# Second FFN opening rebuilt with tokens on the output partitions; transposes, input squares and weight look-ahead rescheduled

A Trainium2 kernel in Tile, reviewed for correctness before it was run.

## The reference

~~~python
import math
import jax, jax.numpy as jnp
from jax import lax
import numpy as np
D_MODEL = 1024
BATCH = 1
SEQ = 256
DEPTH = 1
D_MIX = D_MODEL
N_ATTN_HEADS = 8
ATTN_HEAD_DIM = 64
D_ATTN = N_ATTN_HEADS * ATTN_HEAD_DIM
D_POOL = D_MIX - D_ATTN
POOL_WINDOWS = (2, 4, 8, 16)
N_POOL_GROUPS = len(POOL_WINDOWS)
POOL_GROUP_DIM = D_POOL // N_POOL_GROUPS
D_IN = 3 * D_ATTN + D_POOL
MOBA_BLOCK = 256
MOBA_TOPK = 3
Q_CHUNK = 32
N_MEM = 256
XA_HEADS = 4
XA_HEAD_DIM = D_MODEL // XA_HEADS
D_FF = 2816
MACARON_WEIGHT = 0.5
RMS_EPS = 1e-6
kernel_name = "hybrid_moba_pool_macaron_block"
def rmsnorm(x, g):
    xf = x.astype(jnp.float32)
    r = lax.rsqrt(jnp.mean(xf * xf, axis=-1, keepdims=True) + RMS_EPS)
    return (xf * r).astype(x.dtype) * g
def swiglu(h, w_gate, w_up, w_down):
    return (jax.nn.silu(h @ w_gate) * (h @ w_up)) @ w_down
def alibi_slopes(n_heads):
    s = 2.0 ** (-8.0 * np.arange(1, n_heads + 1) / n_heads)
    return jnp.asarray(s, dtype=jnp.float32)
def moba_attention(q, k, v, slopes):
    B, H, S, dh = q.shape
    L = MOBA_BLOCK
    s_pad = ((S + L - 1) // L) * L
    pad = s_pad - S
    kp = jnp.pad(k, ((0, 0), (0, 0), (0, pad), (0, 0)))
    vp = jnp.pad(v, ((0, 0), (0, 0), (0, pad), (0, 0)))
    nb = s_pad // L
    n_sel = min(MOBA_TOPK, nb)
    kb = kp.reshape(B, H, nb, L, dh)
    vb = vp.reshape(B, H, nb, L, dh)
    k_mean = jnp.mean(kb, axis=3)
    qs = q * (dh ** -0.5)
    bi = jnp.arange(B)[:, None, None, None]
    hi = jnp.arange(H)[None, :, None, None]
    lpos = jnp.arange(L)
    slot = jnp.arange(n_sel)
    blk_ids = jnp.arange(nb)
    n_chunks = S // Q_CHUNK
    def chunk(c):
        start = c * Q_CHUNK
        qc = lax.dynamic_slice_in_dim(qs, start, Q_CHUNK, axis=2)
        qpos = start + jnp.arange(Q_CHUNK)
        qpos_f = qpos.astype(jnp.float32)
        own = start // L
        gate = jnp.einsum('bhqd,bhnd->bhqn', qc, k_mean).astype(jnp.float32)
        gate = jnp.where(blk_ids < own, gate, -jnp.inf)
        _, idx = lax.top_k(gate, n_sel)
        slot_ok = slot < own
        k_sel = kb[bi, hi, idx]
        v_sel = vb[bi, hi, idx]
        kpos_sel = (idx[..., None] * L + lpos).astype(jnp.float32)
        s_sel = (jnp.einsum('bhqd,bhqrld->bhqrl', qc, k_sel).astype(jnp.float32)
                 - slopes[:, None, None, None] * (qpos_f[:, None, None] - kpos_sel))
        s_sel = jnp.where(slot_ok[:, None], s_sel, -jnp.inf)
        k_own = lax.dynamic_index_in_dim(kb, own, axis=2, keepdims=False)
        v_own = lax.dynamic_index_in_dim(vb, own, axis=2, keepdims=False)
        kpos_own = own * L + lpos
        s_own = (jnp.einsum('bhqd,bhld->bhql', qc, k_own).astype(jnp.float32)
                 - slopes[:, None, None] * (qpos_f[:, None] - kpos_own.astype(jnp.float32)[None, :]))
        s_own = jnp.where(kpos_own[None, :] <= qpos[:, None], s_own, -jnp.inf)
        scores = jnp.concatenate([s_sel.reshape(B, H, Q_CHUNK, n_sel * L), s_own], axis=-1)
        p = jax.nn.softmax(scores, axis=-1)
        p_sel = p[..., :n_sel * L].reshape(B, H, Q_CHUNK, n_sel, L).astype(v.dtype)
        p_own = p[..., n_sel * L:].astype(v.dtype)
        return (jnp.einsum('bhqrl,bhqrld->bhqd', p_sel, v_sel)
                + jnp.einsum('bhql,bhld->bhqd', p_own, v_own))
    outs = lax.map(chunk, jnp.arange(n_chunks))
    return outs.transpose(1, 2, 0, 3, 4).reshape(B, H, S, dh)
def multiscale_pool(p, pool_w, pool_scale):
    B, S, C = p.shape
    pf = p.reshape(B, S, N_POOL_GROUPS, POOL_GROUP_DIM).astype(jnp.float32)
    cs = jnp.concatenate([jnp.zeros((B, 1, N_POOL_GROUPS, POOL_GROUP_DIM), jnp.float32),
                          lax.cumsum(pf, axis=1)], axis=1)
    t = jnp.arange(S)
    outs = []
    for g, w in enumerate(POOL_WINDOWS):
        lo = jnp.maximum(t + 1 - w, 0)
        cnt = (t + 1 - lo).astype(jnp.float32)
        mean = (cs[:, 1:, g] - cs[:, lo, g]) / cnt[None, :, None]
        outs.append(mean - pf[:, :, g])
    d = jnp.stack(outs, axis=2).astype(p.dtype)
    y = jnp.einsum('bsgc,gcd->bsgd', d, pool_w)
    return y.reshape(B, S, C) * pool_scale
def memory_cross_attention(h, mem_n, wq, wkv, wo):
    B, S, _ = h.shape
    M = mem_n.shape[1]
    q = (h @ wq).reshape(B, S, XA_HEADS, XA_HEAD_DIM)
    kv = mem_n @ wkv
    k = kv[..., :D_MODEL].reshape(B, M, XA_HEADS, XA_HEAD_DIM)
    v = kv[..., D_MODEL:].reshape(B, M, XA_HEADS, XA_HEAD_DIM)
    s = jnp.einsum('bshd,bmhd->bhsm', q, k).astype(jnp.float32) * (XA_HEAD_DIM ** -0.5)
    p = jax.nn.softmax(s, axis=-1).astype(v.dtype)
    o = jnp.einsum('bhsm,bmhd->bshd', p, v).reshape(B, S, XA_HEADS * XA_HEAD_DIM)
    return o @ wo
def setup_inputs(seed: int = 0) -> dict:
    key = jax.random.key(seed)
    ks = jax.random.split(key, 24)
    def nrm(k, shape, fan_in):
        return jax.random.normal(k, shape, jnp.float32) * fan_in ** -0.5
    def gain(k, shape):
        return 1.0 + 0.1 * jax.random.normal(k, shape, jnp.float32)
    L = DEPTH
    return {
        "x": jax.random.normal(ks[0], (BATCH, SEQ, D_MODEL), jnp.float32),
        "mem": jax.random.normal(ks[1], (BATCH, N_MEM, D_MODEL), jnp.float32),
        "ffn1_pre_g": gain(ks[2], (L, D_MODEL)),
        "ffn1_w_gate": nrm(ks[3], (L, D_MODEL, D_FF), D_MODEL),
        "ffn1_w_up": nrm(ks[4], (L, D_MODEL, D_FF), D_MODEL),
        "ffn1_w_down": nrm(ks[5], (L, D_FF, D_MODEL), D_FF),
        "ffn1_post_g": gain(ks[6], (L, D_MODEL)),
        "mix_pre_g": gain(ks[7], (L, D_MODEL)),
        "w_in": nrm(ks[8], (L, D_MODEL, D_IN), D_MODEL),
        "pool_w": nrm(ks[9], (L, N_POOL_GROUPS, POOL_GROUP_DIM, POOL_GROUP_DIM), POOL_GROUP_DIM),
        "pool_scale": gain(ks[10], (L, D_POOL)),
        "w_out": nrm(ks[11], (L, D_MIX, D_MODEL), D_MIX),
        "mix_post_g": gain(ks[12], (L, D_MODEL)),
        "xa_pre_g": gain(ks[13], (L, D_MODEL)),
        "mem_g": gain(ks[14], (L, D_MODEL)),
        "xa_wq": nrm(ks[15], (L, D_MODEL, XA_HEADS * XA_HEAD_DIM), D_MODEL),
        "xa_wkv": nrm(ks[16], (L, D_MODEL, 2 * XA_HEADS * XA_HEAD_DIM), D_MODEL),
        "xa_wo": nrm(ks[17], (L, XA_HEADS * XA_HEAD_DIM, D_MODEL), XA_HEADS * XA_HEAD_DIM),
        "xa_post_g": gain(ks[18], (L, D_MODEL)),
        "ffn2_pre_g": gain(ks[19], (L, D_MODEL)),
        "ffn2_w_gate": nrm(ks[20], (L, D_MODEL, D_FF), D_MODEL),
        "ffn2_w_up": nrm(ks[21], (L, D_MODEL, D_FF), D_MODEL),
        "ffn2_w_down": nrm(ks[22], (L, D_FF, D_MODEL), D_FF),
        "ffn2_post_g": gain(ks[23], (L, D_MODEL)),
    }
def reference(x, mem, ffn1_pre_g, ffn1_w_gate, ffn1_w_up, ffn1_w_down, ffn1_post_g,
              mix_pre_g, w_in, pool_w, pool_scale, w_out, mix_post_g,
              xa_pre_g, mem_g, xa_wq, xa_wkv, xa_wo, xa_post_g,
              ffn2_pre_g, ffn2_w_gate, ffn2_w_up, ffn2_w_down, ffn2_post_g):
    B, S, _ = x.shape
    slopes = alibi_slopes(N_ATTN_HEADS)
    for l in range(DEPTH):
        h = rmsnorm(x, ffn1_pre_g[l])
        f = swiglu(h, ffn1_w_gate[l], ffn1_w_up[l], ffn1_w_down[l])
        x = x + MACARON_WEIGHT * rmsnorm(f, ffn1_post_g[l])
        h = rmsnorm(x, mix_pre_g[l])
        proj = h @ w_in[l]
        q = proj[..., :D_ATTN]
        k = proj[..., D_ATTN:2 * D_ATTN]
        v = proj[..., 2 * D_ATTN:3 * D_ATTN]
        p_in = proj[..., 3 * D_ATTN:]
        to_heads = lambda t: t.reshape(B, S, N_ATTN_HEADS, ATTN_HEAD_DIM).transpose(0, 2, 1, 3)
        attn = moba_attention(to_heads(q), to_heads(k), to_heads(v), slopes)
        attn = attn.transpose(0, 2, 1, 3).reshape(B, S, D_ATTN)
        pool = multiscale_pool(p_in, pool_w[l], pool_scale[l])
        y = jnp.concatenate([attn, pool], axis=-1) @ w_out[l]
        x = x + rmsnorm(y, mix_post_g[l])
        h = rmsnorm(x, xa_pre_g[l])
        mem_n = rmsnorm(mem, mem_g[l])
        c = memory_cross_attention(h, mem_n, xa_wq[l], xa_wkv[l], xa_wo[l])
        x = x + rmsnorm(c, xa_post_g[l])
        h = rmsnorm(x, ffn2_pre_g[l])
        f = swiglu(h, ffn2_w_gate[l], ffn2_w_up[l], ffn2_w_down[l])
        x = x + MACARON_WEIGHT * rmsnorm(f, ffn2_post_g[l])
    return x
_drawn_inputs = setup_inputs
def setup_inputs(seed=0):
    import zlib
    import numpy as np
    out = dict(_drawn_inputs(seed))
    spreads = {}
    factors = {}
    for name, (base, spread) in spreads.items():
        noise = np.random.default_rng([zlib.crc32(name.encode()), seed]).standard_normal(out[name].shape)
        drawn = base * np.exp(spread * noise) if base else spread * noise
        out[name] = __import__('jax').numpy.asarray(drawn.astype(out[name].dtype))
    for name, factor in factors.items():
        out[name] = (out[name] * factor).astype(out[name].dtype)
    return out
~~~

## The kernel before

This version passed the check below.

Parts that the change does not touch are left out, as marked.

~~~python
import numpy as np
import concourse.bass as bass
import concourse.bacc as bacc
import concourse.tile as tile
from concourse import mybir
from concourse.bass_utils import run_bass_kernel_spmd
F32 = mybir.dt.float32
F32R = mybir.dt.float32r
AF = mybir.ActivationFunctionType
ALU = mybir.AluOpType
AX = mybir.AxisListType
PSUM = bass.MemoryType.PSUM
P = 128
D = 1024
S = 256
ND = D // P
NF = 2816 // P
HEADS = 8
XH = 4
WINDOWS = (2, 4, 8, 16)
EPS = 1e-6
NEG = -1e30
PAD = 16
UNIT = 8
LEAD = 4
LATE = 3
LAG = 4
GAINS = ("ffn1_pre_g", "mix_pre_g", "xa_pre_g", "mem_g", "ffn2_pre_g", "pool_scale")
POSTS = ("ffn1_post_g", "mix_post_g", "xa_post_g", "ffn2_post_g")
class Program:
    def __init__(self):
        self.steps, self.tiles = [], []
    def add(self, run, tiles=()):
        self.steps.append(run)
        self.tiles.extend(tiles)
class Weights:
    def __init__(self, nc, pools, dram, tiles):
        self.nc, self.pools, self.dram = nc, pools, dram
        self.tiles = tiles
        self.n_units = len(tiles) // UNIT
        self.made, self.pos = 0, 0
        self.raw, self.split = {}, {}
        self.later = []
        self.pace = []
    def _load(self, u, n=2):
        if u >= self.n_units or u in self.raw:
            return
        n = min(n, self.n_units - u)
        t = self.pools["raw"].tile([P, 2, UNIT * P], F32, name="wraw")
        self.nc.sync.dma_start(t[:, :n, :], self.dram[u:u + n].rearrange("u p n -> p u n"))
        for i in range(n):
            self.raw[u + i] = t[:, i, :]
    def _make(self, u, engine=None):
        self._load(u)
        raw = self.raw[u]
        hi = self.pools["hi"].tile([P, UNIT * P], F32R, name="whi")
        lo = self.pools["lo"].tile([P, UNIT * P], F32R, name="wlo")
        eng = self.nc.gpsimd if engine == "pool" else self.nc.vector
        self.nc.scalar.copy(hi, raw)
        eng.tensor_tensor(lo, raw, hi.bitcast(F32), op=ALU.subtract)
# ... lines 61 to 63 left out
    def open_in_parts(self, n_units, load, split):
        h = UNIT * P // 2
        steps = []
        for u in range(n_units):
            if u % 2 == 0:
                pair = self.pools["raw"].tile([P, 2, UNIT * P], F32, name="wraw")
            raw = pair[:, u % 2, :]
            hi = self.pools["hi"].tile([P, UNIT * P], F32R, name="whi")
            lo = self.pools["lo"].tile([P, UNIT * P], F32R, name="wlo")
            for i in range(2):
                n = 2 if u == i == 0 else 1
                parts = [slice(i * h + j * h // n, i * h + (j + 1) * h // n) for j in range(n)]
                load(2 * u + i)
                for s in parts:
                    self.nc.sync.dma_start(raw[:, s], self.dram[u, :, s])
                steps.append((raw, hi, lo, parts))
            self.raw[u], self.split[u] = raw, (hi, lo)
        self.made = n_units
        self._load(n_units, 1)
        self._load(n_units + 1, 1)
        for c, (raw, hi, lo, parts) in enumerate(steps):
            hi_x, lo_x = split(c)
            hi_x()
            for s in parts:
                self.nc.scalar.copy(hi[:, s], raw[:, s])
            lo_x()
            for s in parts:
                self.nc.vector.tensor_tensor(lo[:, s], raw[:, s], hi[:, s].bitcast(F32), op=ALU.subtract)
    def defer(self, run):
        self.later.append(run)
    def flush(self):
        while self.later:
            self.later.pop(0)()
    def get(self, n=1):
        u, i = divmod(self.pos, UNIT)
        if i == 0:
            ahead, engine = self.pace.pop(0) if self.pace else (LEAD, None)
            while self.made <= min(u + ahead, self.n_units - 1):
                self._make(self.made, engine)
                self.made += 1
            now, self.later = self.later, []
            for run in now:
                run()
        self.pos += n
        assert i + n <= UNIT
        hi, lo = self.split[u]
        s = slice(i * P, (i + n) * P)
        return hi[:, s], lo[:, s]
def build(nc, io, tiles_only=False):
    pr = Program()
    st = {}
    def small(name="sm"):
        return st["psm"].tile([P, 512], F32, name=name, tag="sm")
    def accum():
        return st["pacc"].tile([P, 512], F32, name="acc")
    def tmp(shape, name, **kw):
        return st["tmp"].tile(shape, F32, name=name, **kw)
    def keep(shape, name):
        return st["keep"].tile(shape, F32, name=name)
    def xsplit():
        return st["xs"].tile([P, ND, 2 * S], F32R, name="xs")
# ... lines 125 to 131 left out
    def table(func):
        pr.add(lambda: st["tc"].keep_in_program_order(nc.scalar.preload_act_table(func)))
    def product(o, w, X, first, last):
        hi, lo = w
        nc.tensor.matmul(o, lo, X[:, :S], start=first, stop=False, skip_group_check=True)
        nc.tensor.matmul(o, hi, X[:, :S], start=False, stop=False, skip_group_check=True)
        nc.tensor.matmul(o, hi, X[:, S:], start=False, stop=last, skip_group_check=True)
    def halves(ps):
        return [ps[:, :S], ps[:, S:]]
    def split_hi(X, k, src, g):
        nc.scalar.activation(X[:, k, :S], src, AF.Copy, scale=g)
    def split_lo(X, k, src, g):
        nc.vector.scalar_tensor_tensor(X[:, k, S:], src, g, X[:, k, :S].bitcast(F32),
                                       op0=ALU.mult, op1=ALU.subtract)
    def split_plain(X, k, src, eng=nc and nc.vector):
        nc.scalar.copy(X[:, k, :S], src)
        eng.tensor_tensor(X[:, k, S:], src, X[:, k, :S].bitcast(F32), op=ALU.subtract)
    def chunk(name, X, nk, col, evac, alloc=accum):
        def run():
            ps = alloc()[:, :S]
            for k in range(nk):
                product(ps, st["w"].get(), st[X][:, k, :], k == 0, k == nk - 1)
            evac(ps)
        pr.add(run, [(name, k * P, col) for k in range(nk)])
    def pair(name, X, cols, done, between=None, alloc=accum):
        names = [name] * 2 if isinstance(name, str) else name
        box = []
# ... lines 159 to 167 left out
        for s in range(2):
            pr.add(half(s), [(names[s], k * P, cols[s]) for k in range(ND)])
            if between and not s:
                between()
    def group(name, X, cols, done, before=None, hi_first=False):
        def run():
            ps = [accum() for _ in range(2)]
            o = [h for p in ps for h in halves(p)]
            def by_lo(ws, k, first):
                for i, (hi, lo) in enumerate(ws):
                    nc.tensor.matmul(o[i], lo, st[X][:, k, :S], start=first and i % 2 == 0,
                                     stop=k == ND - 1 and hi_first, skip_group_check=True)
            def by_hi(ws, k, first):
                for i, (hi, lo) in enumerate(ws):
                    nc.tensor.matmul(o[i], hi, st[X][:, k, :S], start=first and i % 2 == 0,
                                     stop=False, skip_group_check=True)
                    nc.tensor.matmul(o[i], hi, st[X][:, k, S:], start=False,
                                     stop=k == ND - 1 and not hi_first, skip_group_check=True)
            steps = (by_hi, by_lo) if hi_first else (by_lo, by_hi)
            for k in range(ND):
                if before:
                    before(k)
                ws = [st["w"].get() for _ in cols]
                for i, by in enumerate(steps):
                    by(ws, k, k == i == 0)
            done(ps)
        names = [name] * len(cols) if isinstance(name, str) else name
        pr.add(run, [(n, k * P, c) for k in range(ND) for n, c in zip(names, cols)])
    def rows(name, X, c0, done):
        box = []
        def step(q):
            def run():
                if q == 0:
                    box.extend([accum(), accum()])
                for k in (2 * q, 2 * q + 1):
                    hi, lo = st["w"].get(4)
                    for t in range(2):
                        a = st[X][:, k, t * P:(t + 1) * P]
                        b = st[X][:, k, S + t * P:S + (t + 1) * P]
                        nc.tensor.matmul(box[t], a, hi, start=k == 0, stop=False)
                        nc.tensor.matmul(box[t], a, lo, start=False, stop=False)
                        nc.tensor.matmul(box[t], b, hi, start=False, stop=k == ND - 1)
                if q == 3:
                    done(box)
            return run
        return [(step(q), [(name, k * P, c0 + c * P) for k in (2 * q, 2 * q + 1) for c in range(4)])
                for q in range(4)]
    def sums_root(sums, name):
        s = tmp([P, 2], "rs")
        nc.vector.tensor_reduce(s, sums, axis=AX.X, op=ALU.add)
        inverse_root(s, name)
    def inverse_root(sums, name):
        s = tmp([P, 2], "rt")
        nc.scalar.activation(s, sums, AF.Sqrt, bias=st["eps"], scale=1.0 / D)
        r = st["r" + name] = keep([P, 2], "rc" + name)
        nc.vector.reciprocal(r, s)
    def rms_spread(name):
        pb = small("pb")
        r = st["r" + name]
        for t in range(2):
            nc.tensor.matmul(pb[:, t * P:(t + 1) * P], r[:, t:t + 1].to_broadcast([P, P]), st["ident"],
                             start=True, stop=True)
        return pb
    def row_product(X, acc, k, first, last, t, d, w):
        a = X[:, k, t * P:(t + 1) * P]
        b = X[:, k, S + t * P:S + (t + 1) * P]
        hi, lo = w[0][:, d], w[1][:, d]
        o = acc[t][d.start // 512]
        nc.tensor.matmul(o, a, hi, start=first, stop=False, skip_group_check=True)
        nc.tensor.matmul(o, a, lo, start=False, stop=False, skip_group_check=True)
        nc.tensor.matmul(o, b, hi, start=False, stop=last, skip_group_check=True)
    HALVES = [slice(0, 512), slice(512, 1024)]
    def row_acc():
        st["acc"] = [[accum() for _ in HALVES] for _ in range(2)]
    def row_step(X, k, first):
        w = st["w"].get(UNIT)
        for t in range(2):
            for d in HALVES:
                row_product(X, st["acc"], k, first, False, t, d, w)
    def row_sums(parts, ks, ws, t, factor, later=None):
        ys = st["ys"]
        s = tmp([P, 8], "fs")
        last = len(HALVES) - 1
        for i, d in enumerate(HALVES):
            for j, (k, w) in enumerate(zip(ks, ws)):
                row_product(parts(k), st["acc"], 0, False, j == len(ks) - 1, t, d, w)
            a = st["acc"][t][i]
            q = tmp([P, 512], "q")
            nc.scalar.activation(q, a, AF.Square, accum_out=s[:, i:i + 1])
            def scaled(a=a, d=d):
                nc.vector.scalar_tensor_tensor(ys[:, t, d], a, factor, st["post"][:, d], op0=ALU.mult, op1=ALU.mult)
            if i == last and later is not None:
                later.append(scaled)
            else:
                scaled()
            if i == 0:
                nc.vector.tensor_scalar(s[:, 4:5], s[:, 0:1], 1.0 / D, EPS, op0=ALU.mult, op1=ALU.add)
        return s, last
    def row_root(sums):
        s, last = sums
        nc.scalar.activation(s[:, 5:6], s[:, last:last + 1], AF.Sqrt, bias=s[:, 4:5], scale=1.0 / D)
        nc.vector.reciprocal(s[:, 6:7], s[:, 5:6])
        return s[:, 6:7]
    def quarter(i):
        return slice(i * S, (i + 1) * S)
    def row_add(t, d, r):
        x = st["xt"][:, t, d]
        nc.vector.scalar_tensor_tensor(x, st["ys"][:, t, d], r, x, op0=ALU.mult, op1=ALU.add)
    def x_turn(t, chunks, alloc):
        ps = alloc()
        for i, c in enumerate(chunks):
            nc.tensor.transpose(ps[:, i * P:(i + 1) * P], st["xt"][:, t, c * P:(c + 1) * P], st["ident"])
            st["turned", t, c] = ps[:, i * P:(i + 1) * P]
    def x_root():
        sums_root(st["xsum"], "x")
    def x_spread():
        pb = rms_spread("x")
        rB = st["rBx"] = keep([P, S], "rBx")
        nc.scalar.copy(rB, pb[:, :S])
    def post_load(i):
        st["post"] = keep([P, D], "post")
        sp(st["post"], io["post"][i:i + 1, :].to_broadcast([P, D]))
    def row_end(parts, ks, weights, factor, nxt, pre, fillers):
        box = {}
        def x_hi(t, c):
            nc.scalar.activation(st[nxt][:, c, t * P:(t + 1) * P], st["turned", t, c], AF.Copy, scale=gain(pre, c))
        def x_lo(t, c):
            X = st[nxt]
            nc.vector.scalar_tensor_tensor(X[:, c, S + t * P:S + (t + 1) * P], st["turned", t, c], gain(pre, c),
                                           X[:, c, t * P:(t + 1) * P].bitcast(F32), op0=ALU.mult, op1=ALU.subtract)
        def products():
            st["w"].pace = [(LEAD, None)] * (LATE - 1) + [(LEAD - 1, None)]
            ws = [st["w"].get(UNIT) for _ in ks]
            st["w"].flush()
            st["ys"] = keep([P, 2, D], "y")
            r = row_root(row_sums(parts, ks, ws, 0, factor))
            st[nxt] = xsplit()
            st["xsum"] = tmp([P, 2, 2], "xsum")
            for d in HALVES:
                row_add(0, d, r)
            box["later"] = []
            box["sums"] = row_sums(parts, ks, ws, 1, factor, box["later"])
            x_turn(0, range(4), small)
            x_turn(0, range(4, 8), small)
        def middle():
            r = box["r"] = row_root(box["sums"])
            if not fillers:
                x_hi(0, 0)
                row_add(1, slice(0, P), r)
                x_hi(0, 1)
                return
            for c in range(ND):
                x_hi(0, c)
            for i in range(2):
                row_add(1, quarter(i), r)
            box["later"][0]()
            for i in range(2, 4):
                row_add(1, quarter(i), r)
            for c in range(4):
                x_lo(0, c)
        def turned(i):
            def run():
                cs = range(4 * i, 4 * i + 4)
                x_turn(1, cs, accum)
                if i == 0:
                    for c in range(4, 8):
                        x_lo(0, c)
                for c in cs:
                    x_hi(1, c)
                    x_lo(1, c)
            return run
        def ahead():
            r = box["r"]
            x_turn(1, (0,), accum)
            row_add(1, slice(P, S), r)
            x_lo(0, 0)
            x_turn(1, (1,), accum)
            x_hi(1, 0)
            x_hi(1, 1)
            row_add(1, quarter(1), r)
            x_lo(1, 0)
            x_lo(0, 1)
            x_lo(1, 1)
            box["later"][0]()
        def before(j):
            if fillers and j == 1:
                k_flush()
            if j == 0 and not fillers:
                st["w"].pace = [(2, "dve"), (2, "pool"), (2, "dve"), (3, "dve"), (3, None), (3, None)]
            if j % 2 == 1 and j < 7 and not fillers:
                c = j + 1
                x_turn(1, (c, c + 1), accum)
                for k in (c, c + 1):
                    x_hi(0, k)
                    x_hi(1, k)
                if c < 6:
                    row_add(1, quarter(c // 2 + 1), box["r"])
                for k in (c, c + 1):
                    x_lo(0, k)
                    x_lo(1, k)
            if j in (2, 4, 6, 7):
                rows_square(st["xt"], st["xsum"], {2: 0, 4: 1, 6: 2, 7: 3}[j])
        pr.add(products, weights)
        pr.add(middle)
        for i, f in enumerate(fillers):
            pr.add(*f)
            pr.add(turned(i))
        if not fillers:
            pr.add(ahead)
        return before
    def start():
        X = st["xs_ffn1"] = xsplit()
        st["xf"] = keep([P, ND, S], "y")
        nc.scalar.dma_start(st["gain"], io["gain"])
        nc.gpsimd.memset(st["eps"], EPS)
        nc.gpsimd.memset(st["one"], 1.0)
        nc.scalar.preload_act_table(AF.Sqrt)
        nc.scalar.dma_start(st["xf"][:, 1:3, :], io["x"][:, 1:3, :])
        warm = tmp([P, S], "cmb")
        nc.vector.memset(warm, 0.0)
        ps = small("warm")
        for _ in range(8):
            nc.tensor.matmul(ps[:, :P], warm[:, :P], warm[:, :P], start=True, stop=True)
        def load(c):
            s = {0: slice(0, 1), 2: slice(3, 5), 4: slice(5, 8)}.get(c)
            if s:
                nc.sync.dma_start(st["xf"][:, s, :], io["x"][:, s, :])
        def split(c):
            g = gain("ffn1_pre_g", c)
            return lambda: split_hi(X, c, st["xf"][:, c, :], g), lambda: split_lo(X, c, st["xf"][:, c, :], g)
        st["w"].open_in_parts(ND // 2, load, split)
        nc.scalar.dma_start(st["const"][:, :P], io["const"][:, :P])
        st["xsq"] = tmp([P, 2, S], "q")
        for i in range(2):
            x = st["xf"][:, 4 * i:4 * i + 4, :]
            nc.scalar.activation(x, x, AF.Square)
            nc.vector.tensor_reduce(st["xsq"][:, i, :], x.rearrange("p c s -> p s c"), axis=AX.X, op=ALU.add)
        for g, w in enumerate(WINDOWS):
            nc.vector.tensor_scalar(st["half"][:, g:g + 1], gain("pool_scale", g), 1.0 / w, None, op0=ALU.mult)
    def sp(out, src):
        dma = nc.sync.dma_start(out, src)
        if not st["fixed"]:
            st["tc"].keep_in_program_order(dma)
    def rows_square(src, sums, i):
        t, half = divmod(i, 2)
        q = tmp([P, 512], "q")
        nc.scalar.activation(q, src[:, t, half * 512:(half + 1) * 512], AF.Square,
                             accum_out=sums[:, t, half:half + 1])
    def x_sums():
        ps = small("sums")
        for t in range(2):
            for i in range(2):
                nc.tensor.matmul(ps[:, t:t + 1], st["xsq"][:, i, t * P:(t + 1) * P], st["one"],
                                 start=i == 0, stop=i == 1)
        inverse_root(ps[:, :2], "x")
    def xt_load():
        sp(st["xt"], io["xt"])
    def mem_rows():
        m = st["m"] = keep([P, 2, D], "y")
        sp(m, io["memt"])
    def mem_squares():
        st["tc"].keep_in_program_order(nc.scalar.preload_act_table(AF.Sqrt))
        st["msum"] = tmp([P, 2, 2], "msum", bufs=1)
        for i in range(4):
            rows_square(st["m"], st["msum"], i)
        sums_root(st["msum"], "mem")
        st["tc"].keep_in_program_order(nc.scalar.preload_act_table(AF.Silu))
    def mem_spread():
        pb = rms_spread("mem")
# ... lines 437 to 444 left out
    def mem_chunk(c):
        if c == 0:
            st["xs_mem"] = xsplit()
        t = tmp([P, S], "cmb")
        nc.vector.scalar_tensor_tensor(t, st["m"][:, c, :], gain("mem_g", c), st["rBmem"],
                                       op0=ALU.mult, op1=ALU.mult)
        split_plain(st["xs_mem"], c, t)
    def ffn(n, X, before, aside, last):
        wg, wu, wd = (f"ffn{n}_w_{s}" for s in ("gate", "up", "down"))
        def gate_up(f, done):
            box = []
            def half(s):
                def run():
                    ps = (accum, small)[s]()
                    for k in range(ND):
                        hi, lo = st["w"].get()
                        x = st[X][:, k, :]
                        nc.tensor.matmul(ps[:, S:], lo, x[:, :S], start=k == 0, stop=False, skip_group_check=True)
                        nc.tensor.matmul(ps, hi, x, start=False, stop=k == ND - 1, skip_group_check=True)
                    if s == 0:
                        box.append(st["ffn"].tile([P, 2, S], F32, name="gu", bufs=6))
                    c = tmp([P, S], "cmb")
                    nc.scalar.copy(c, ps[:, S:])
                    nc.vector.tensor_tensor(box[0][:, s, :], ps[:, :S], c, op=ALU.add)
                    if s:
                        done(box[0])
                return run
            return [(half(s), [(w, k * P, f * P) for k in range(ND)]) for s, w in enumerate((wg, wu))]
        def finish(f, t):
            src = t
            if f < 2:
                t = st["ffn"].tile([P, 2, S], F32, name="gu", bufs=6)
                src = src.rearrange("p (i s) -> p i s", i=2)
            nc.vector.tensor_tensor(t, src, st["rBx"][:, None, :].to_broadcast([P, 2, S]), op=ALU.mult)
            def rest():
                nc.scalar.activation(t[:, 0, :], t[:, 0, :], AF.Silu)
                nc.vector.tensor_tensor(t[:, 0, :], t[:, 0, :], t[:, 1, :], op=ALU.mult)
                h = st["h", f] = st["ffn"].tile([P, 1, 2 * S], F32R, name="h", bufs=LAG + 4)
                split_plain(h, 0, t[:, 0, :])
            defer(rest)
        early = []
        first = 2 if n == 1 else 3
        def opened():
            x_spread()
            for f, t in enumerate(early):
                finish(f, t)
        def down(k):
            if k == 0:
                pr.add(row_acc)
            pr.add(lambda: row_step(st["h", k], 0, k == 0), [(wd, k * P, c * P) for c in range(ND)])
        group([wg, wu] * 2, X, [0, 0, P, P], early.extend, before=before, hi_first=n == 1)
        seam(False)
        for f in range(2, NF):
            gate, up = gate_up(f, early.append if f < first + 1 else lambda t, f=f: finish(f, t))
            pr.add(*gate)
            if f == first:
                side(x_sums if n == 1 else x_root)
            if f == first + 1:
                side(opened)
            pr.add(*up)
            for run in aside.get(f, ()):
                pr.add(run)
            for k in {2: [], 3: [], 4: [], 5: [0], 6: [1, 2], 7: [3]}.get(f, [f - LAG]):
                down(k)
        down(NF - LATE - 1)
        ks = list(range(NF - LATE, NF))
        side(lambda: st["w"].defer(roots_next))
        return last(lambda k: st["h", k], ks, [(wd, k * P, c * P) for k in ks for c in range(ND)])
    def roots_next():
        load = nc.scalar.preload_act_table(AF.Sqrt)
        if not st["fixed"]:
            st["tc"].keep_in_program_order(load)
    def last_rows(parts, ks, weights):
        def run():
            ws = [st["w"].get(UNIT) for _ in ks]
            st["w"].flush()
            ys = st["ys"] = keep([P, 2, D], "y")
            for t in range(2):
                r = row_root(row_sums(parts, ks, ws, t, 0.5))
                for i in range(4):
                    d = quarter(i)
                    o, x = ys[:, t, d], st["xt"][:, t, d]
                    if i == 3:
                        nc.scalar.activation(o, o, AF.Copy, scale=r)
                        nc.gpsimd.tensor_tensor(o, o, x, op=ALU.add)
                    else:
                        nc.vector.scalar_tensor_tensor(o, o, r, x, op0=ALU.mult, op1=ALU.add)
                for a, b in ((0, 256), (256, 512), (512, 1024)):
                    nc.sync.dma_start(io["out"][t * P:(t + 1) * P, a:b], ys[:, t, a:b])
        pr.add(run, weights)
    def self_scores(c, alloc):
        ps = [alloc(), alloc()]
        for lo, n, m in ((P, S, 0), (0, P, S)):
            for h in range(2):
                o = 64 * h
                q, k = st["qk"][o:o + 64, c, lo:lo + P], st["qk"][o:o + 64, 4 + c, :n]
                nc.tensor.matmul(ps[h][:, m:m + n], q, k, start=True, stop=True)
        for h in range(2):
            self_softmax(2 * c + h, ps[h])
    def self_softmax(h, ps):
        slope = 2.0 ** (-8.0 * (h + 1) / HEADS)
        s = st["ps"][:, h, :]
        nc.vector.scalar_tensor_tensor(s, ps[:, :3 * P], 0.125 / slope, st["bias"], op0=ALU.mult, op1=ALU.add)
        m = st["mid"].tile([P, 8], F32, name="mx", bufs=8)
        nc.vector.tensor_reduce(m[:, 0:1], s[:, :S], axis=AX.X, op=ALU.max)
        nc.vector.tensor_reduce(m[:, 1:2], s[:, S:], axis=AX.X, op=ALU.max)
        nc.vector.tensor_scalar(m[:, 2:4], m[:, 0:2], -slope, None, op0=ALU.mult)
        nc.scalar.activation(s[:, :S], s[:, :S], AF.Exp, bias=m[:, 2:3], scale=slope, accum_out=m[:, 4:5])
        nc.scalar.activation(s[:, S:], s[:, S:], AF.Exp, bias=m[:, 3:4], scale=slope, accum_out=m[:, 5:6])
        def finish():
            nc.vector.reciprocal(m[:, 6:8], m[:, 4:6])
            nc.vector.tensor_scalar(s[:, :S], s[:, :S], m[:, 6:7], None, op0=ALU.mult)
            nc.vector.tensor_scalar(s[:, S:], s[:, S:], m[:, 7:8], None, op0=ALU.mult)
        defer(finish)
    def self_turn(h, alloc=small):
        s = st["ps"][:, h, :]
        pt = alloc()
        nc.tensor.transpose(pt[:, :P], s[:, S:], st["ident"])
        nc.tensor.transpose(pt[:, P:S], s[:, :P], st["ident"])
        nc.tensor.transpose(pt[:, S:S + P], s[:, P:S], st["ident"])
        nc.scalar.copy(s, pt[:, :3 * P])
    def self_values(c, alloc):
# ... lines 567 to 574 left out
    def pool_in(g):
        def evac(ps):
            a = st["pin", g] = st["self"].tile([P, S + PAD], F32, name=f"pin{g}")
# ... lines 578 to 580 left out
    def pool_windows(g):
        W = S + PAD
        a = st["pin", g]
        aw = st["self"].tile([P, S], F32, name="aw", bufs=2)
# ... lines 585 to 587 left out
        while w < WINDOWS[g]:
            b = st["self"].tile([P, W], F32, name="win", bufs=2)
# ... lines 590 to 605 left out
    def xa_scores(h):
# ... lines 607 to 615 left out
        if h == 0:
            st["xps"] = st["mid"].tile([P, XH, 2, S], F32, name="ps")
        s = st["xps"][:, h]
        m = st["mid"].tile([P, 8], F32, name="mx", bufs=8)
        nc.vector.tensor_reduce(m[:, 0:2], ps.rearrange("p (t m) -> p t m", t=2), axis=AX.X, op=ALU.max)
        nc.vector.scalar_tensor_tensor(m[:, 2:4], m[:, 0:2], -1.0, st["rq"], op0=ALU.mult, op1=ALU.mult)
        for t in range(2):
            nc.scalar.activation(s[:, t, :], ps[:, t * S:(t + 1) * S], AF.Exp, bias=m[:, 2 + t:3 + t],
                                 scale=st["rq"][:, t:t + 1], accum_out=m[:, 4 + t:5 + t])
        def finish():
            nc.vector.reciprocal(m[:, 6:8], m[:, 4:6])
            for t in range(2):
                nc.vector.tensor_scalar(s[:, t, :], s[:, t, :], m[:, 6 + t:7 + t], None, op0=ALU.mult)
        defer(finish)
    def xa_turn(h):
# ... lines 631 to 636 left out
        X = st["xs_pt"][:, 2 * h:2 * h + 2, :]
# ... lines 638 to 640 left out
    def xa_values(h):
        X = st["xs_xao"]
# ... lines 643 to 691 left out
    def enter():
        st["xk"] = st["mid"].tile([P, ND, 2 * S], F32R, name="xk")
    def enter_self():
        st["qk"] = st["self"].tile([P, ND, S], F32, name="qk")
        st["v"] = st["self"].tile([P, 2, 512], F32, name="v")
    waiting = []
    def k_out(c):
        return lambda ps: waiting.append(lambda: split_pair(st["xk"], c, ps))
    def k_flush():
        while waiting:
            waiting.pop(0)()
    def collect(emit, *args, **kw):
# ... lines 704 to 710 left out
    K = [collect(pair, "xa_wkv", "xs_mem", [c * P, (c + 1) * P], k_out(c)) for c in range(0, ND, 2)]
    V = [s for half in range(2)
# ... lines 713 to 716 left out
    def fill_pair():
        for run in K.pop(0):
            pr.add(*run)
    def from_ffn1(parts, ks, weights):
        def to_mid():
            pass
# ... lines 723 to 741 left out
    def enter_mix():
        st["xs_mixo"] = xsplit()
        st["ps"] = st["mid"].tile([P, HEADS, 3 * P], F32, name="ps")
# ... lines 745 to 795 left out
    def enter_xa():
        for n in ("xvh", "xvl"):
            st[n] = st["xa"].tile([P, 2, D], F32R, name=n)
    pr.add(enter_xa)
    side(post_load, 2)
    group("xa_wq", "xs_xa", [c * P for c in range(4)], lambda ps: held.update(q=ps), before=run)
    seam(False)
    def xq_out():
        st["xs_q"] = xsplit()
        for i, ps in enumerate(held["q"]):
            split_pair(st["xs_q"], 2 * i, ps)
    def xq_root():
        x_root()
        rq = st["rq"] = keep([P, 2], "rq")
        nc.vector.tensor_scalar(rq, st["rx"], 1.0 / 16, None, op0=ALU.mult)
    side(xq_out)
    side(xq_root)
    table(AF.Exp)
    for c in (4, 6):
        pair("xa_wq", "xs_xa", [c * P, (c + 1) * P], lambda ps, c=c: split_pair(st["xs_q"], c, ps))
    k = K.pop(0)
    pr.add(*k[0])
# ... lines 818 to 838 left out
    table(AF.Sqrt)
    pr.add(lambda: st.update(xs_xao=xsplit()))
    for h in range(XH):
        side(xa_values, h)
    pr.add(row_acc)
    def wo(k):
        return [("xa_wo", k * P, c * P) for c in range(ND)]
    for k in range(ND - LATE):
        pr.add(lambda k=k: row_step(st["xs_xao"], k, k == 0), wo(k))
    seam(True)
    ks = list(range(ND - LATE, ND))
    run = row_end(lambda k: st["xs_xao"][:, k:k + 1, :], ks, [t for k in ks for t in wo(k)], 1.0,
                  "xs_ffn2", "ffn2_pre_g", [])
    pr.add(("close", "xa"))
    pr.add(("close", "mid"))
    pr.add(("open", "ffn"))
    ffn(2, "xs_ffn2", run, {6: [lambda: post_load(3)]}, last_rows)
    if tiles_only:
        return pr.tiles
    with tile.TileContext(nc) as tc:
        with (tc.tile_pool(name="keep", bufs=1) as kp,
              tc.tile_pool(name="raw", bufs=4) as raw,
              tc.tile_pool(name="hi", bufs=LEAD + 2) as hi,
              tc.tile_pool(name="lo", bufs=LEAD + 2) as lo,
              tc.tile_pool(name="xs", bufs=3) as xs,
              tc.tile_pool(name="tmp", bufs=2) as tp,
              tc.tile_pool(name="psm", bufs=2, space=PSUM) as psm,
              tc.tile_pool(name="pacc", bufs=6, space=PSUM) as pacc,
              tc.manual_schedule(engines={mybir.EngineType.PE})):
            st.update(tc=tc, keep=kp, xs=xs, tmp=tp, psm=psm, pacc=pacc)
            st["xt"] = keep([P, 2, D], "xt")
            st["gain"] = keep([P, len(GAINS) * ND], "gain")
            st["half"] = keep([P, 4], "half")
            st["eps"] = keep([P, 1], "eps")
            st["one"] = keep([P, 1], "one")
            st["const"] = keep([P, 4 * P + 4 * PAD], "const")
            st["ident"] = st["const"][:, :P]
            st["bias"] = st["const"][:, P:4 * P]
            st["rcnt"] = st["const"][:, 4 * P:].rearrange("p (g t) -> p g t", g=4)
            st["poolw"] = keep([P, 4, P], "poolw")
            keep([P, 64], "margin")
            tmp([P, 440], "margin", bufs=1)
            st["w"] = Weights(nc, dict(raw=raw, hi=hi, lo=lo), io["w"], pr.tiles)
            area = {}
            for step in pr.steps:
                if not isinstance(step, tuple):
                    step()
                    continue
                if step[0] == "seam":
                    st["fixed"] = step[1]
                    if step[1]:
                        region = tc.manual_schedule()
                        region.__enter__()
                    else:
                        region.__exit__(None, None, None)
                    continue
                what, name = step
                if what == "close":
                    area.pop(name).__exit__(None, None, None)
                    continue
                area[name] = tc.tile_pool(name=name, bufs=1)
                st[name] = area[name].__enter__()
            area.pop("ffn").__exit__(None, None, None)
    return pr.tiles
def constants():
    i = np.arange(P)[:, None]
    k = np.arange(S)[None, :]
    ident = np.eye(P, dtype=np.float32)
    far = np.where(k <= i + P, k - (i + P), NEG)
    near = np.where(k[:, :P] <= i, k[:, :P] - i, NEG)
    t = np.arange(PAD)
    cnt = np.stack([w / np.minimum(t + 1, w) for w in WINDOWS]).reshape(1, -1)
    return np.concatenate([ident, far, near, np.broadcast_to(cnt, (P, 4 * PAD))], axis=1).astype(np.float32)
def kernel(**inputs):
    a = {n: np.asarray(v) for n, v in inputs.items()}
    def features_first(m):
        return np.ascontiguousarray(m[0].T.reshape(ND, P, S).transpose(1, 0, 2))
    def tokens_first(m):
        return np.ascontiguousarray(m[0].reshape(2, P, D).transpose(1, 0, 2))
    tiles = build(None, None, tiles_only=True)
    units = len(tiles) // UNIT
    assert units * UNIT == len(tiles)
    w = np.empty((units, P, UNIT * P), np.float32)
    for j, (name, r, c) in enumerate(tiles):
        u, i = divmod(j, UNIT)
        w[u, :, i * P:(i + 1) * P] = a[name][0, r:r + P, c:c + P]
# ... lines 925 to 940 left out
    io = {n: nc.dram_tensor(n, v.shape, mybir.dt.from_np(v.dtype), kind="ExternalInput").ap()
          for n, v in arrays.items()}
    io["out"] = nc.dram_tensor("out_0_dram", (S, D), F32, kind="ExternalOutput").ap()
# ... lines 944 to 947 left out
~~~

## The change

The change fills the tensor engine across the seam from cross-attention to the second FFN. The first 256 gate and up columns are now computed with tokens on the output partitions, token half 0 first, so those products can start while half 1 of the residual is still being normalised and turned. The result is gated with the per-row reciprocal root and transposed back later, and the weight pools gain one buffer so that four units can be held during this stage. In the first FFN the input squares move out of the opening and are summed by a tree of adds in place.

~~~diff
--- before.py
+++ after.py
@@ -88,8 +88,12 @@
                 self.nc.scalar.copy(hi[:, s], raw[:, s])
             lo_x()
             for s in parts:
                 self.nc.vector.tensor_tensor(lo[:, s], raw[:, s], hi[:, s].bitcast(F32), op=ALU.subtract)
+    def ahead(self, n):
+        while self.made <= min((self.pos - 1) // UNIT + n, self.n_units - 1):
+            self._make(self.made)
+            self.made += 1
     def defer(self, run):
         self.later.append(run)
     def flush(self):
         while self.later:
@@ -243,15 +247,17 @@
         w = st["w"].get(UNIT)
         for t in range(2):
             for d in HALVES:
                 row_product(X, st["acc"], k, first, False, t, d, w)
-    def row_sums(parts, ks, ws, t, factor, later=None):
+    def row_sums(parts, ks, ws, t, factor, later=None, between={}):
         ys = st["ys"]
         s = tmp([P, 8], "fs")
         last = len(HALVES) - 1
         for i, d in enumerate(HALVES):
             for j, (k, w) in enumerate(zip(ks, ws)):
                 row_product(parts(k), st["acc"], 0, False, j == len(ks) - 1, t, d, w)
+                if (i, j) in between:
+                    between[i, j]()
             a = st["acc"][t][i]
             q = tmp([P, 512], "q")
             nc.scalar.activation(q, a, AF.Square, accum_out=s[:, i:i + 1])
             def scaled(a=a, d=d):
@@ -295,9 +301,9 @@
             X = st[nxt]
             nc.vector.scalar_tensor_tensor(X[:, c, S + t * P:S + (t + 1) * P], st["turned", t, c], gain(pre, c),
                                            X[:, c, t * P:(t + 1) * P].bitcast(F32), op0=ALU.mult, op1=ALU.subtract)
         def products():
-            st["w"].pace = [(LEAD, None)] * (LATE - 1) + [(LEAD - 1, None)]
+            st["w"].pace = [(LEAD, None)] * (LATE - 1) + [(LEAD - 1 if fillers else LEAD, None)]
             ws = [st["w"].get(UNIT) for _ in ks]
             st["w"].flush()
             st["ys"] = keep([P, 2, D], "y")
             r = row_root(row_sums(parts, ks, ws, 0, factor))
@@ -305,27 +311,34 @@
             st["xsum"] = tmp([P, 2, 2], "xsum")
             for d in HALVES:
                 row_add(0, d, r)
             box["later"] = []
-            box["sums"] = row_sums(parts, ks, ws, 1, factor, box["later"])
-            x_turn(0, range(4), small)
-            x_turn(0, range(4, 8), small)
+            between = {} if fillers else {(1, i): lambda i=i: turn_first(i) for i in range(2)}
+            box["sums"] = row_sums(parts, ks, ws, 1, factor, box["later"], between)
+            if fillers:
+                for i in range(2):
+                    x_turn(0, range(4 * i, 4 * i + 4), small)
+        def turn_first(i):
+            x_turn(0, range(4 * i, 4 * i + 4), small)
+            if i == 0:
+                for c in range(3):
+                    x_hi(0, c)
         def middle():
-            r = box["r"] = row_root(box["sums"])
-            if not fillers:
-                x_hi(0, 0)
-                row_add(1, slice(0, P), r)
-                x_hi(0, 1)
+            if fillers:
+                r = row_root(box["sums"])
+                for c in range(ND):
+                    x_hi(0, c)
+                for i in range(2):
+                    row_add(1, quarter(i), r)
+                box["later"][0]()
+                for i in range(2, 4):
+                    row_add(1, quarter(i), r)
+                for c in range(4):
+                    x_lo(0, c)
                 return
-            for c in range(ND):
-                x_hi(0, c)
-            for i in range(2):
-                row_add(1, quarter(i), r)
-            box["later"][0]()
-            for i in range(2, 4):
-                row_add(1, quarter(i), r)
             for c in range(4):
-                x_lo(0, c)
+                x_lo(0, c) if c < 3 else (x_hi(0, c), x_lo(0, c))
+            box["r"] = row_root(box["sums"])
         def turned(i):
             def run():
                 cs = range(4 * i, 4 * i + 4)
                 x_turn(1, cs, accum)
@@ -335,47 +348,53 @@
                 for c in cs:
                     x_hi(1, c)
                     x_lo(1, c)
             return run
-        def ahead():
-            r = box["r"]
-            x_turn(1, (0,), accum)
-            row_add(1, slice(P, S), r)
-            x_lo(0, 0)
-            x_turn(1, (1,), accum)
-            x_hi(1, 0)
-            x_hi(1, 1)
-            row_add(1, quarter(1), r)
-            x_lo(1, 0)
-            x_lo(0, 1)
-            x_lo(1, 1)
-            box["later"][0]()
         def before(j):
-            if fillers and j == 1:
+            if j == 1:
                 k_flush()
-            if j == 0 and not fillers:
-                st["w"].pace = [(2, "dve"), (2, "pool"), (2, "dve"), (3, "dve"), (3, None), (3, None)]
-            if j % 2 == 1 and j < 7 and not fillers:
-                c = j + 1
-                x_turn(1, (c, c + 1), accum)
-                for k in (c, c + 1):
-                    x_hi(0, k)
-                    x_hi(1, k)
-                if c < 6:
-                    row_add(1, quarter(c // 2 + 1), box["r"])
-                for k in (c, c + 1):
-                    x_lo(0, k)
-                    x_lo(1, k)
             if j in (2, 4, 6, 7):
                 rows_square(st["xt"], st["xsum"], {2: 0, 4: 1, 6: 2, 7: 3}[j])
+        def early(k):
+            r = box["r"]
+            if k == 0:
+                for c in range(4, ND):
+                    x_hi(0, c)
+                for i in range(2):
+                    row_add(1, quarter(i), r)
+                x_lo(0, 4)
+                box["later"][0]()
+                for c in range(5, ND):
+                    x_lo(0, c)
+                for i in range(2, 4):
+                    row_add(1, quarter(i), r)
+                for i in range(2):
+                    rows_square(st["xt"], st["xsum"], i)
+            if k == 6:
+                x_turn(1, range(4), small)
+                for c in range(4):
+                    x_hi(1, c)
+                for c in range(4):
+                    x_lo(1, c)
+        def late(k):
+            if k == 0:
+                x_turn(1, range(4, 8), small)
+                for c in range(4, 8):
+                    x_hi(1, c)
+                for c in range(4, 8):
+                    x_lo(1, c)
+                for i in range(2, 4):
+                    rows_square(st["xt"], st["xsum"], i)
+            if k == 2:
+                x_root()
+            if k in (1, 3, 5):
+                st["w"].ahead(k // 2 + 1)
         pr.add(products, weights)
         pr.add(middle)
         for i, f in enumerate(fillers):
             pr.add(*f)
             pr.add(turned(i))
-        if not fillers:
-            pr.add(ahead)
-        return before
+        return before if fillers else (early, late)
     def start():
         X = st["xs_ffn1"] = xsplit()
         st["xf"] = keep([P, ND, S], "y")
         nc.scalar.dma_start(st["gain"], io["gain"])
@@ -396,13 +415,8 @@
             g = gain("ffn1_pre_g", c)
             return lambda: split_hi(X, c, st["xf"][:, c, :], g), lambda: split_lo(X, c, st["xf"][:, c, :], g)
         st["w"].open_in_parts(ND // 2, load, split)
         nc.scalar.dma_start(st["const"][:, :P], io["const"][:, :P])
-        st["xsq"] = tmp([P, 2, S], "q")
-        for i in range(2):
-            x = st["xf"][:, 4 * i:4 * i + 4, :]
-            nc.scalar.activation(x, x, AF.Square)
-            nc.vector.tensor_reduce(st["xsq"][:, i, :], x.rearrange("p c s -> p s c"), axis=AX.X, op=ALU.add)
         for g, w in enumerate(WINDOWS):
             nc.vector.tensor_scalar(st["half"][:, g:g + 1], gain("pool_scale", g), 1.0 / w, None, op0=ALU.mult)
     def sp(out, src):
         dma = nc.sync.dma_start(out, src)
@@ -412,14 +426,21 @@
         t, half = divmod(i, 2)
         q = tmp([P, 512], "q")
         nc.scalar.activation(q, src[:, t, half * 512:(half + 1) * 512], AF.Square,
                              accum_out=sums[:, t, half:half + 1])
+    def x_squares():
+        for i in range(2):
+            x = st["xf"][:, 4 * i:4 * i + 4, :]
+            nc.scalar.activation(x, x, AF.Square)
+        n = ND
+        while n > 1:
+            n //= 2
+            x = st["xf"][:, :n, :]
+            nc.vector.tensor_tensor(x, x, st["xf"][:, n:2 * n, :], op=ALU.add)
     def x_sums():
         ps = small("sums")
         for t in range(2):
-            for i in range(2):
-                nc.tensor.matmul(ps[:, t:t + 1], st["xsq"][:, i, t * P:(t + 1) * P], st["one"],
-                                 start=i == 0, stop=i == 1)
+            nc.tensor.matmul(ps[:, t:t + 1], st["xf"][:, 0, t * P:(t + 1) * P], st["one"], start=True, stop=True)
         inverse_root(ps[:, :2], "x")
     def xt_load():
         sp(st["xt"], io["xt"])
     def mem_rows():
@@ -482,26 +503,68 @@
                 h = st["h", f] = st["ffn"].tile([P, 1, 2 * S], F32R, name="h", bufs=LAG + 4)
                 split_plain(h, 0, t[:, 0, :])
             defer(rest)
         early = []
-        first = 2 if n == 1 else 3
+        first = 3 if n == 1 else 2
         def opened():
             x_spread()
             for f, t in enumerate(early):
-                finish(f, t)
+                finish(f + (2 if n == 2 else 0), t)
+        def row_group(early, late):
+            def run():
+                st["w"].pace = [(3 - i, None) for i in range(4)]
+                ws = [st["w"].get(4) for _ in range(ND)]
+                ps = [accum() for _ in range(2)]
+                for t, ahead in enumerate((early, late)):
+                    for k, (hi, lo) in enumerate(ws):
+                        ahead(k)
+                        a = st[X][:, k, t * P:(t + 1) * P]
+                        b = st[X][:, k, S + t * P:S + (t + 1) * P]
+                        nc.tensor.matmul(ps[t], a, hi, start=k == 0, stop=False)
+                        nc.tensor.matmul(ps[t], a, lo, start=False, stop=False)
+                        nc.tensor.matmul(ps[t], b, hi, start=False, stop=k == ND - 1)
+                st["rows"] = ps
+                st["w"].pace = [(n, None) for n in (2, 2, 3, 3, 3)]
+            pr.add(run, [(n, k * P, c * P) for k in range(ND) for n in (wg, wu) for c in range(2)])
+        def row_h():
+            st["hrow"] = []
+            for t, ps in enumerate(st["rows"]):
+                r = st["rx"][:, t:t + 1]
+                g = st["ffn"].tile([P, S], F32, name="hrow", bufs=2)
+                nc.scalar.activation(g, ps[:, :S], AF.Silu, scale=r)
+                nc.vector.scalar_tensor_tensor(g, ps[:, S:], r, g, op0=ALU.mult, op1=ALU.mult)
+                st["hrow"].append(g)
+        def turn_h():
+            ps = small("ht")
+            for c in range(2):
+                for t in range(2):
+                    nc.tensor.transpose(ps[:, c * S + t * P:c * S + (t + 1) * P],
+                                        st["hrow"][t][:, c * P:(c + 1) * P], st["ident"])
+            for c in range(2):
+                h = st["h", c] = st["ffn"].tile([P, 1, 2 * S], F32R, name="h", bufs=LAG + 4)
+                split_plain(h, 0, ps[:, c * S:(c + 1) * S])
         def down(k):
             if k == 0:
                 pr.add(row_acc)
             pr.add(lambda: row_step(st["h", k], 0, k == 0), [(wd, k * P, c * P) for c in range(ND)])
-        group([wg, wu] * 2, X, [0, 0, P, P], early.extend, before=before, hi_first=n == 1)
+        if n == 1:
+            group([wg, wu] * 2, X, [0, 0, P, P], early.extend, before=before, hi_first=True)
+        else:
+            row_group(*before)
         seam(False)
+        if n == 2:
+            side(row_h)
         for f in range(2, NF):
             gate, up = gate_up(f, early.append if f < first + 1 else lambda t, f=f: finish(f, t))
             pr.add(*gate)
-            if f == first:
-                side(x_sums if n == 1 else x_root)
+            if f == 2 and n == 1:
+                side(x_squares)
+            if f == first and n == 1:
+                side(x_sums)
             if f == first + 1:
                 side(opened)
+            if f == 5 and n == 2:
+                side(turn_h)
             pr.add(*up)
             for run in aside.get(f, ()):
                 pr.add(run)
             for k in {2: [], 3: [], 4: [], 5: [0], 6: [1, 2], 7: [3]}.get(f, [f - LAG]):
@@ -857,10 +920,10 @@
         return pr.tiles
     with tile.TileContext(nc) as tc:
         with (tc.tile_pool(name="keep", bufs=1) as kp,
               tc.tile_pool(name="raw", bufs=4) as raw,
-              tc.tile_pool(name="hi", bufs=LEAD + 2) as hi,
-              tc.tile_pool(name="lo", bufs=LEAD + 2) as lo,
+              tc.tile_pool(name="hi", bufs=LEAD + 3) as hi,
+              tc.tile_pool(name="lo", bufs=LEAD + 3) as lo,
               tc.tile_pool(name="xs", bufs=3) as xs,
               tc.tile_pool(name="tmp", bufs=2) as tp,
               tc.tile_pool(name="psm", bufs=2, space=PSUM) as psm,
               tc.tile_pool(name="pacc", bufs=6, space=PSUM) as pacc,
~~~

## The check

The check is the build for the chip, then a run in the instruction-level simulator with its race detector on. The run must end, and the outputs must be finite and agree with the reference within bounds. The ways it can end:

A. it passes
B. a data race: two accesses to the same memory (SBUF, PSUM or DRAM) that nothing orders, a PSUM bank conflict among them
C. a semaphore race: a wait that different increments can meet, or an increment or clear that is not ordered with a wait and can change what the wait sees
D. deadlock or hang: instructions wait on each other for ever, whether the build finds the cycle, the simulator stops, or the run times out
E. NaN or inf turns up in an output or on the way
F. wrong values: finite, but they differ from the reference by more than the check allows
G. a read of memory that was never written or still holds another tile's data, or an access out of bounds
H. the build refuses the kernel: no space, an operand or instruction that the hardware rules do not allow, or a check of the builder such as low-precision accumulation
I. the chip stops the program with an error

## The review, before the run

**Weight slots (hi and lo, 7 each).** Call the three late units of `products` u0..u0+2.
- The pace is now LEAD for all three, so units up to u0+6 are made. That is 7 live units in 7 slots. u0+6 takes the slot of u0-1, whose matmuls are earlier in PE order.
- `row_group` holds ug=u0+3 to ug+3. Its pace 3,2,1,0 never asks beyond ug+3, so it makes nothing.
- `ahead(1..3)` computes `(self.pos - 1) // UNIT` = ug+3 and makes ug+4, ug+5, ug+6. They take the slots of u0..u0+2, whose last matmuls precede the row group.
- The pace 2,2,3,3,3 then makes ug+7 at unit ug+5, when row-group units are already consumed. No cycle.

**Tile list against `get`.** The row group lists k, then gate/up, then two columns. Each `get(4)` therefore yields gate 0..255 beside up 0..255. It has 32 tiles, as the old group did, so unit alignment holds.

**Fixed-order region.**
- PE issues the half-0 transposes between products of `acc[1][1]`. They need `row_add(0, d, r)`, which is already earlier in DVE order.
- ACT runs `x_hi(0,0..2)` before the last Square, and that Square needs the product after the second transpose batch. Those transposes need only `row_add` and a free small bank.
- `x_lo(0,0..3)` comes before `row_root`, and row_add(1, …) after it. `early(0)` emits the remaining half-0 splits before any row-group matmul.
- The transposes at `early(6)` and `late(0)` read quarters written in `early(0)`. The dependencies are acyclic.

**PSUM.**
- `psm` has two banks. The four transposed batches rotate through them; each reuse follows the `x_hi`/`x_lo` reads of the old batch.
- `pacc` holds four accumulators plus two row-group outputs, exactly 6. `row_h` frees the two long before `row_acc` at f=5.
- Each row-group output fills its own bank with one `start`. The interleaved transposes go to other banks, so they clear no accumulation bits of that group.

**`rx` and scaling.** `late` runs `rows_square` for half 1 at k=0, after all residual adds, and `x_root` at k=2. `row_h` and `x_spread` come later. `silu(r*gate)*(r*up)` matches the reference because `xs_ffn2` carries the gain but not r.

**h tiles.** First writes go h2, h3, h4, h0, h1, h5. Six are live at `down(0)`, with 8 slots. `turn_h` places feature chunk c, token half t at `c*S+t*P`, the layout `row_step` expects. h0 exists before `down(0)` at f=5.

**`early` list.** For n=2 it holds only f=2, hence the `+2` in `opened`. For n=1 it holds f=0..3, and `gu` peaks at 5 of 6 in code order, as n=2 did before.

**x_squares.** Adds of 4, 2 and 1 chunks leave the sum in `xf[:,0]`. Outputs alias inputs exactly. `xf` now lives until `x_sums` at f=3, and `mem_rows` reuses its tag "y". Tile makes the new first write wait for every reader of the old tile. The point where `mem_rows` runs is not shown.

**Callers.** Only the call with `[]` returns the tuple, and it goes to `row_group(*before)`.

**Least trust: SBUF space.** The two pools grow by 8 KiB per partition and `hrow` by 2 KiB.
- The permanent pools were about 163 KiB and become 171.
- The FFN area is about 30 KiB, which fits easily.
- `mid` plus `self` show about 48.6 KiB, giving near 220 KiB. The Trainium skill's SBUF page gives 224 KiB active and about 208 after descriptor scratch.
- The old kernel already needed about 211.5 KiB by this count and built, so the scratch must be smaller here. About 4 KiB would remain for tiles not shown.

**Numerics.** The three hi/lo products are the same as elsewhere; only the order of sums changes.

A 80%, B 2%, C 1%, D 5%, E 1%, F 3%, G 1%, H 6%, I 1%.

Forecast: A.

## The result

The version passed the check. It also gave the right result on a Trainium2 chip.

## Why

No earlier try and no run with a part left out is shown. The pass and the correct chip result are the evidence; the rest is read from the code, and every "would have" below is not run.

**Weight slots.** Let u0..u0+2 be the three late units of `products`. With LEAD = 4 on each, units through u0+6 are made before any of the three is multiplied. Seven units are then live, and `bufs=LEAD + 3` gives seven slots. The row group holds u0+3..u0+6, and its pace `[(3 - i, None) for i in range(4)]` asks for nothing beyond u0+6. `ahead` then makes u0+7..u0+9 in the slots of u0..u0+2. Their last matmuls are in `row_sums` for t=1, earlier in PE order.

With the old six slots, u0+6 would need the slot of u0. The ACT copy into u0+6 comes in code before the products that read u0. In the fixed order ACT would then have held its Squares and the first root until the last product that reads u0, the `(1, 0)` product of `row_sums` for t=1. PE issues that product before the transposes that need the root, and nothing shown makes it wait for ACT, so the printed code points to a stall there and does not prove a cycle.

**Order in the fixed region.** The half-0 transposes sit between products of `acc[1][1]`, at keys `(1, 0)` and `(1, 1)`. They need only `row_add(0, d, r)`, which is emitted earlier, and the two small banks. ACT's `x_hi(0, c)` for c = 0..2 precedes the last Square, and its source transposes precede the last products that Square needs.

The half-1 adds follow `row_root` in `middle` and are all emitted in `early(0)`. The half-1 transposes come at `early(6)` and `late(0)`. By then all hi and lo splits of the old bank contents have been emitted, so the reuse of the two banks points backwards in every queue.

**Accumulators.** Four row accumulators and two row-group outputs fill the six `pacc` slots exactly. Each row-group output has its own bank, with `start=k == 0` on one matmul only. The interleaved transposes write `small` banks, so they cannot clear its written-bits; the Trainium skill's PSUM page says a clear covers the whole bank.

**Layout.** The tile list runs k, then gate/up, then column. `get(4)` therefore gives gate 0..255 and up 0..255, matching `ps[:, :S]` and `ps[:, S:]`. Tokens are on partitions, so `st["rx"][:, t:t + 1]` is the right per-partition scale. `turn_h` puts chunk c, half t at `c * S + t * P`, the layout `row_step` slices.

The list entry for n=2 is f=2, and `finish(f + (2 if n == 2 else 0), t)` keeps it there. Without the offset it would have entered the `f < 2` branch, whose rearrange expects a two-dimensional source.

**Root.** The half-1 squares are emitted in `late(0)`, after all four half-1 adds, and `x_root` follows at k=2. A root emitted before the last squares would have read columns of `xsum` not yet written.

**Input squares.** The adds of 4, 2 and 1 chunks leave the sum in `xf[:, 0]`, and each output aliases its first input exactly. `xf` now lives until `x_sums` at f=3 and shares tag "y" with `mem_rows`. Tile orders that reuse.

**Not settled.** The place where `mem_rows` is called is in lines left out, as are `side` and `seam`. The build shows that SBUF suffices, but not how much is left.

## On a chip

The version also gave the right result on a Trainium2 chip, so correctness was confirmed for that run. The new `row_h` and `x_root` rest on the Sqrt and Silu tables; the Trainium skill's ScalarE page gives sqrt a loose error budget and advises measuring. No timing is shown, so whether the new schedule is faster stays open.

## The review in hindsight

The forecast was right. A main step was the slot count: "That is 7 live units in 7 slots", followed by showing that `row_group` makes nothing and that `ahead` reuses only slots whose matmuls come earlier on PE. With the walk through the fixed region, that answered the deadlock risk in the seam as printed.

The space argument was weaker. It reached "near 220 KiB" against a quoted 208 and closed the gap by inferring a smaller scratch from the old kernel's build. That supports the forecast but does not bound the roughly 4 KiB it had left; the build settled the question.

The review noticed that `xf` now lives longer under tag "y", and relied on Tile's wait for its readers. That wait rules out an overwrite but not a cycle, which would need `mem_rows` to be emitted before `x_sums` and `x_sums` to wait on something that the write in `mem_rows` holds back. The review rightly said the place is not shown.

## What to carry to other kernels

When a change raises look-ahead, count the units live at the worst point and compare with the pool's slots, then check that each reused slot's last reader comes in code before the write that takes the slot; if it does not, trace whether that reader waits on anything the write holds back. When transposes are interleaved with an open accumulation group, confirm that they go to other PSUM banks. When an output changes from features to tokens on the partitions, recheck the weight-tile order, the axis of the scale and the layout after the turn back. When a tile's last reader moves later, find the next tile of the same tag and compare their places in the code.
